# Overflow blocks of the expert stage: row gather issued one block ahead on the Pool queue, with the Pool loop's fences and the stage-end waits revised

A Trainium2 kernel in raw Bass, reviewed for correctness before it was run.

## The reference

~~~python
import math, functools
import jax, jax.numpy as jnp
from jax import lax
import numpy as np
D_MODEL = 1024
BATCH = 1
SEQ = 128
DEPTH = 2
DEC_BATCH = 1
DEC_SEQ = 256
PAST_LEN = 128
GRID_W = 64
Q_BLOCK = 128
EPS = 1e-6
ROPE_THETA = 10000.0
N_EVEN = (DEPTH + 1) // 2
N_ODD = DEPTH // 2
N_MOD = 6
HY_DIM = D_MODEL // 2
HY_ORDER = 2
FILT_EMB = 33
FILT_BANDS = (FILT_EMB - 1) // 2
FILT_HIDDEN = 64
HY_MIN_DECAY = math.log(1e-2) / 1.5
HY_MAX_DECAY = math.log(1e-2) / 0.3
GQA_HEADS = 8
GQA_KV_HEADS = 2
GQA_HEAD_DIM = 64
GQA_Q = GQA_HEADS * GQA_HEAD_DIM
GQA_KV = GQA_KV_HEADS * GQA_HEAD_DIM
EVEN_IN = (HY_ORDER + 1) * HY_DIM + GQA_Q + 2 * GQA_KV
EVEN_OUT = HY_DIM + GQA_Q
MLA_HEADS = 16
MLA_NOPE_DIM = 64
MLA_ROPE_DIM = 32
MLA_QK_DIM = MLA_NOPE_DIM + MLA_ROPE_DIM
MLA_V_DIM = 64
MLA_Q_RANK = 256
MLA_KV_RANK = 128
ODD_IN = MLA_Q_RANK + MLA_KV_RANK + MLA_ROPE_DIM
ODD_OUT = MLA_HEADS * MLA_V_DIM
N_EXPERTS = 16
N_GROUPS = 4
EXPERTS_PER_GROUP = N_EXPERTS // N_GROUPS
TOP_K = 2
D_EXPERT = 256
kernel_name = 'hybrid_diffusion_hyena_gqa_mla_moe_step'
def _rmsnorm(x, g):
    xf = x.astype(jnp.float32)
    y = xf * lax.rsqrt(jnp.mean(xf * xf, axis=-1, keepdims=True) + EPS)
    return (y * g.astype(jnp.float32)).astype(x.dtype)
def _grid_positions(n):
    rows = n // GRID_W
    row = jnp.repeat(jnp.arange(rows, dtype=jnp.int32), GRID_W)
    col = jnp.tile(jnp.arange(GRID_W, dtype=jnp.int32), rows)
    return row, col
def _rope_axis(x, pos):
    npair = x.shape[-1] // 2
    freqs = ROPE_THETA ** (-jnp.arange(npair, dtype=jnp.float32) / npair)
    ang = pos.astype(jnp.float32)[:, None] * freqs[None, :]
    cos = jnp.cos(ang)[None, :, None, :]
    sin = jnp.sin(ang)[None, :, None, :]
    xf = x.astype(jnp.float32)
    x1, x2 = xf[..., :npair], xf[..., npair:]
    return jnp.concatenate([x1 * cos - x2 * sin, x2 * cos + x1 * sin], axis=-1).astype(x.dtype)
def _rope_2d(x):
    row, col = _grid_positions(x.shape[1])
    half = x.shape[-1] // 2
    return jnp.concatenate([_rope_axis(x[..., :half], row), _rope_axis(x[..., half:], col)], axis=-1)
def _rope_tail(x, n_pass):
    return jnp.concatenate([x[..., :n_pass], _rope_2d(x[..., n_pass:])], axis=-1)
def _attend(q, k, v):
    b, lq, h, dh = q.shape
    hkv = k.shape[2]
    grp = h // hkv
    nb = lq // Q_BLOCK
    qb = q.reshape(b, nb, Q_BLOCK, hkv, grp, dh).transpose(1, 0, 2, 3, 4, 5)
    kf = k.astype(jnp.float32)
    vf = v.astype(jnp.float32)
    scale = dh ** -0.5
    def one_block(qblk):
        s = jnp.einsum('bqkgd,bskd->bkgqs', qblk.astype(jnp.float32), kf) * scale
        p = jax.nn.softmax(s, axis=-1)
        return jnp.einsum('bkgqs,bskd->bqkgd', p, vf)
    o = lax.map(one_block, qb)
    o = o.transpose(1, 0, 2, 3, 4, 5).reshape(b, lq, h, v.shape[-1])
    return o.astype(q.dtype)
def _short_conv3(u, w, b):
    zero = jnp.zeros_like(u[:, :1])
    prev = jnp.concatenate([zero, u[:, :-1]], axis=1)
    nxt = jnp.concatenate([u[:, 1:], zero], axis=1)
    return w[0] * prev + w[1] * u + w[2] * nxt + b
def _hyena_spectrum(n, w1, b1, w2, b2, w3, b3, freq):
    f32 = jnp.float32
    t01 = jnp.linspace(0.0, 1.0, n, dtype=f32)
    w = (2.0 * math.pi / n) * jnp.arange(n, dtype=f32)
    bands = jnp.linspace(1e-4, FILT_BANDS - 1, FILT_BANDS, dtype=f32)
    z = jnp.concatenate([t01[:, None], jnp.cos(w[:, None] * bands[None, :]),
                         -jnp.sin(w[:, None] * bands[None, :])], axis=-1)
    fr = freq.astype(f32)
    h = jnp.sin(fr * (z @ w1.astype(f32) + b1.astype(f32)))
    h = jnp.sin(fr * (h @ w2.astype(f32) + b2.astype(f32)))
    h = (h @ w3.astype(f32) + b3.astype(f32)).reshape(n, HY_ORDER, 2, HY_DIM)
    deltas = jnp.abs(jnp.linspace(HY_MIN_DECAY, HY_MAX_DECAY, HY_DIM, dtype=f32))
    h = h * jnp.exp(-t01[:, None] * deltas[None, :])[:, None, None, :]
    h_fwd, h_bwd = h[:, :, 0], h[:, :, 1]
    filt2n = jnp.concatenate([h_fwd, jnp.zeros((1, HY_ORDER, HY_DIM), f32), h_bwd[:0:-1]], axis=0)
    filt2n = filt2n * lax.rsqrt(jnp.sum(filt2n * filt2n, axis=0, keepdims=True) + EPS)
    return jnp.fft.rfft(filt2n, axis=0)
def _hyena(u, conv_w, conv_b, spec, bias):
    n = u.shape[1]
    uc = _short_conv3(u, conv_w, conv_b)
    v, x1, x2 = jnp.split(uc, HY_ORDER + 1, axis=-1)
    def long_conv(z, spec_o, b_o):
        zf = z.astype(jnp.float32)
        y = jnp.fft.irfft(jnp.fft.rfft(zf, n=2 * n, axis=1) * spec_o[None], n=2 * n, axis=1)[:, :n]
        return y + b_o.astype(jnp.float32) * zf
    z = x1.astype(jnp.float32) * long_conv(v, spec[:, 0], bias[0])
    z = x2.astype(jnp.float32) * long_conv(z, spec[:, 1], bias[1])
    return z.astype(u.dtype)
def _moe(h, router_w, router_bias, w_gate, w_up, w_down):
    b, n, d = h.shape
    x = h.reshape(b * n, d)
    scores = jax.nn.sigmoid(jnp.dot(x.astype(jnp.float32), router_w.astype(jnp.float32)))
    sel = scores + router_bias.astype(jnp.float32)
    group_score = jnp.sum(lax.top_k(sel.reshape(-1, N_GROUPS, EXPERTS_PER_GROUP), TOP_K)[0], axis=-1)
    g_best = jnp.argmax(group_score, axis=-1)
    in_group = (jnp.arange(N_EXPERTS) // EXPERTS_PER_GROUP)[None, :] == g_best[:, None]
    _, idx = lax.top_k(jnp.where(in_group, sel, -jnp.inf), TOP_K)
    wsel = jnp.take_along_axis(scores, idx, axis=-1)
    wsel = wsel / jnp.sum(wsel, axis=-1, keepdims=True)
    gates = jnp.sum(jax.nn.one_hot(idx, N_EXPERTS, dtype=jnp.float32) * wsel[..., None], axis=1)
    a = jnp.einsum('td,edf->tef', x, w_gate)
    up = jnp.einsum('td,edf->tef', x, w_up)
    mid = jax.nn.silu(a) * up * gates[:, :, None].astype(x.dtype)
    y = jnp.einsum('tef,efd->td', mid, w_down)
    return y.reshape(b, n, d)
def setup_inputs(seed: int = 0) -> dict:
    key = jax.random.key(seed)
    ks = iter(jax.random.split(key, 64))
    def nrm(shape, scale=1.0):
        return jax.random.normal(next(ks), shape, jnp.float32) * scale
    def gain(shape):
        return 1.0 + nrm(shape, 0.02)
    return {
        'x_prompt': nrm((BATCH, SEQ, D_MODEL)),
        'x_sample': nrm((DEC_BATCH, DEC_SEQ, D_MODEL)),
        'cache_gqa_k': nrm((DEC_BATCH, N_EVEN, PAST_LEN, GQA_KV_HEADS, GQA_HEAD_DIM)),
        'cache_gqa_v': nrm((DEC_BATCH, N_EVEN, PAST_LEN, GQA_KV_HEADS, GQA_HEAD_DIM)),
        'cache_mla_ckv': nrm((DEC_BATCH, N_ODD, PAST_LEN, MLA_KV_RANK)),
        'cache_mla_krope': nrm((DEC_BATCH, N_ODD, PAST_LEN, MLA_ROPE_DIM)),
        'c': nrm((DEC_BATCH, D_MODEL)),
        'c_ctx': nrm((D_MODEL,)),
        'norm_mix': gain((DEPTH, D_MODEL)),
        'norm_ffn': gain((DEPTH, D_MODEL)),
        'w_mod': nrm((DEPTH, D_MODEL, N_MOD * D_MODEL), 0.5 * D_MODEL ** -0.5),
        'b_mod': nrm((DEPTH, N_MOD * D_MODEL), 0.02),
        'ev_w_in': nrm((N_EVEN, D_MODEL, EVEN_IN), D_MODEL ** -0.5),
        'ev_conv_w': nrm((N_EVEN, 3, (HY_ORDER + 1) * HY_DIM), 0.5),
        'ev_conv_b': nrm((N_EVEN, (HY_ORDER + 1) * HY_DIM), 0.02),
        'ev_filt_w1': nrm((N_EVEN, FILT_EMB, FILT_HIDDEN), FILT_EMB ** -0.5),
        'ev_filt_b1': nrm((N_EVEN, FILT_HIDDEN), 0.02),
        'ev_filt_w2': nrm((N_EVEN, FILT_HIDDEN, FILT_HIDDEN), FILT_HIDDEN ** -0.5),
        'ev_filt_b2': nrm((N_EVEN, FILT_HIDDEN), 0.02),
        'ev_filt_w3': nrm((N_EVEN, FILT_HIDDEN, HY_ORDER * 2 * HY_DIM), FILT_HIDDEN ** -0.5),
        'ev_filt_b3': nrm((N_EVEN, HY_ORDER * 2 * HY_DIM), 0.02),
        'ev_filt_freq': gain((N_EVEN, FILT_HIDDEN)),
        'ev_hy_bias': nrm((N_EVEN, HY_ORDER, HY_DIM), 0.5),
        'ev_q_norm': gain((N_EVEN, GQA_HEAD_DIM)),
        'ev_k_norm': gain((N_EVEN, GQA_HEAD_DIM)),
        'ev_w_out': nrm((N_EVEN, EVEN_OUT, D_MODEL), EVEN_OUT ** -0.5),
        'od_w_in': nrm((N_ODD, D_MODEL, ODD_IN), D_MODEL ** -0.5),
        'od_q_lora_norm': gain((N_ODD, MLA_Q_RANK)),
        'od_kv_lora_norm': gain((N_ODD, MLA_KV_RANK)),
        'od_w_uq': nrm((N_ODD, MLA_Q_RANK, MLA_HEADS * MLA_QK_DIM), MLA_Q_RANK ** -0.5),
        'od_w_ukv': nrm((N_ODD, MLA_KV_RANK, MLA_HEADS * (MLA_NOPE_DIM + MLA_V_DIM)), MLA_KV_RANK ** -0.5),
        'od_q_norm': gain((N_ODD, MLA_QK_DIM)),
        'od_k_norm': gain((N_ODD, MLA_QK_DIM)),
        'od_w_out': nrm((N_ODD, ODD_OUT, D_MODEL), ODD_OUT ** -0.5),
        'router_w': nrm((D_MODEL, N_EXPERTS), D_MODEL ** -0.5),
        'router_bias': nrm((N_EXPERTS,), 0.01),
        'moe_w_gate': nrm((DEPTH, N_EXPERTS, D_MODEL, D_EXPERT), D_MODEL ** -0.5),
        'moe_w_up': nrm((DEPTH, N_EXPERTS, D_MODEL, D_EXPERT), D_MODEL ** -0.5),
        'moe_w_down': nrm((DEPTH, N_EXPERTS, D_EXPERT, D_MODEL), D_EXPERT ** -0.5),
    }
def reference(x_prompt, x_sample, cache_gqa_k, cache_gqa_v, cache_mla_ckv, cache_mla_krope, c,
              c_ctx, norm_mix, norm_ffn, w_mod, b_mod,
              ev_w_in, ev_conv_w, ev_conv_b, ev_filt_w1, ev_filt_b1, ev_filt_w2, ev_filt_b2,
              ev_filt_w3, ev_filt_b3, ev_filt_freq, ev_hy_bias, ev_q_norm, ev_k_norm, ev_w_out,
              od_w_in, od_q_lora_norm, od_kv_lora_norm, od_w_uq, od_w_ukv, od_q_norm, od_k_norm, od_w_out,
              router_w, router_bias, moe_w_gate, moe_w_up, moe_w_down):
    def modulation(cond, l):
        return jax.nn.silu(cond) @ w_mod[l] + b_mod[l]
    def even_mixer(h, i, ctx_k=None, ctx_v=None):
        b, n, _ = h.shape
        u = h @ ev_w_in[i]
        s0 = (HY_ORDER + 1) * HY_DIM
        u_hy, q, k, v = jnp.split(u, [s0, s0 + GQA_Q, s0 + GQA_Q + GQA_KV], axis=-1)
        spec = _hyena_spectrum(n, ev_filt_w1[i], ev_filt_b1[i], ev_filt_w2[i], ev_filt_b2[i],
                               ev_filt_w3[i], ev_filt_b3[i], ev_filt_freq[i])
        y_hy = _hyena(u_hy, ev_conv_w[i], ev_conv_b[i], spec, ev_hy_bias[i])
        q = _rmsnorm(q.reshape(b, n, GQA_HEADS, GQA_HEAD_DIM), ev_q_norm[i])
        k = _rmsnorm(k.reshape(b, n, GQA_KV_HEADS, GQA_HEAD_DIM), ev_k_norm[i])
        v = v.reshape(b, n, GQA_KV_HEADS, GQA_HEAD_DIM)
        if ctx_k is None:
            o = _attend(q, k, v)
        else:
            q = _rope_2d(q)
            k = _rope_2d(k)
            o = _attend(q, jnp.concatenate([ctx_k, k], axis=1), jnp.concatenate([ctx_v, v], axis=1))
        y = jnp.concatenate([y_hy, o.reshape(b, n, GQA_Q)], axis=-1) @ ev_w_out[i]
        return y, (k, v)
    def mla_kv(c_kv, k_rope, i):
        b, n, _ = c_kv.shape
        kv = (c_kv @ od_w_ukv[i]).reshape(b, n, MLA_HEADS, MLA_NOPE_DIM + MLA_V_DIM)
        k_nope, v = jnp.split(kv, [MLA_NOPE_DIM], axis=-1)
        k_pe = jnp.broadcast_to(k_rope[:, :, None, :], (b, n, MLA_HEADS, MLA_ROPE_DIM))
        k = _rmsnorm(jnp.concatenate([k_nope, k_pe], axis=-1), od_k_norm[i])
        return k, v
    def odd_mixer(h, i, ctx_ckv=None, ctx_krope=None):
        b, n, _ = h.shape
        u = h @ od_w_in[i]
        c_q, c_kv, k_rope = jnp.split(u, [MLA_Q_RANK, MLA_Q_RANK + MLA_KV_RANK], axis=-1)
        c_q = _rmsnorm(c_q, od_q_lora_norm[i])
        c_kv = _rmsnorm(c_kv, od_kv_lora_norm[i])
        q = _rmsnorm((c_q @ od_w_uq[i]).reshape(b, n, MLA_HEADS, MLA_QK_DIM), od_q_norm[i])
        k, v = mla_kv(c_kv, k_rope, i)
        if ctx_ckv is not None:
            q = _rope_tail(q, MLA_NOPE_DIM)
            k = _rope_tail(k, MLA_NOPE_DIM)
            k_c, v_c = mla_kv(ctx_ckv, ctx_krope, i)
            k = jnp.concatenate([k_c, k], axis=1)
            v = jnp.concatenate([v_c, v], axis=1)
        o = _attend(q, k, v)
        return o.reshape(b, n, ODD_OUT) @ od_w_out[i], (c_kv, k_rope)
    def layer(x, l, mod, mixer):
        sh1, sc1, g1, sh2, sc2, g2 = jnp.split(mod, N_MOD, axis=-1)
        y, aux = mixer(_rmsnorm(x, norm_mix[l]) * (1.0 + sc1) + sh1)
        x = x + g1 * y
        h = _rmsnorm(x, norm_ffn[l]) * (1.0 + sc2) + sh2
        x = x + g2 * _moe(h, router_w, router_bias, moe_w_gate[l], moe_w_up[l], moe_w_down[l])
        return x, aux
    xc = x_prompt
    st_k, st_v, st_ckv, st_kr = [], [], [], []
    for l in range(DEPTH):
        i = l // 2
        mod = modulation(c_ctx, l)
        if l % 2 == 0:
            xc, (k_c, v_c) = layer(xc, l, mod, functools.partial(even_mixer, i=i))
            st_k.append(k_c)
            st_v.append(v_c)
        else:
            xc, (ckv_c, kr_c) = layer(xc, l, mod, functools.partial(odd_mixer, i=i))
            st_ckv.append(ckv_c)
            st_kr.append(kr_c)
    y_prompt = xc
    state_gqa_k = jnp.stack(st_k, axis=1)
    state_gqa_v = jnp.stack(st_v, axis=1)
    state_mla_ckv = jnp.stack(st_ckv, axis=1)
    state_mla_krope = jnp.stack(st_kr, axis=1)
    xs = x_sample
    for l in range(DEPTH):
        i = l // 2
        mod = modulation(c, l)[:, None, :]
        if l % 2 == 0:
            mixer = functools.partial(even_mixer, i=i, ctx_k=cache_gqa_k[:, i], ctx_v=cache_gqa_v[:, i])
        else:
            mixer = functools.partial(odd_mixer, i=i, ctx_ckv=cache_mla_ckv[:, i], ctx_krope=cache_mla_krope[:, i])
        xs, _ = layer(xs, l, mod, mixer)
    y_sample = xs
    return (y_prompt, y_sample, state_gqa_k, state_gqa_v, state_mla_ckv, state_mla_krope)
_drawn_inputs = setup_inputs
def setup_inputs(seed=0):
    import zlib
    import numpy as np
    out = dict(_drawn_inputs(seed))
    spreads = {}
    factors = {'cache_gqa_v': 3.049,
     'cache_mla_ckv': 2.74,
     'cache_mla_krope': 7.827,
     'ev_filt_freq': 3.438,
     'ev_q_norm': 8.0,
     'od_q_lora_norm': 8.0,
     'od_kv_lora_norm': 2.849,
     'od_q_norm': 4.945,
     'od_k_norm': 8.0}
    for name, (base, spread) in spreads.items():
        noise = np.random.default_rng([zlib.crc32(name.encode()), seed]).standard_normal(out[name].shape)
        drawn = base * np.exp(spread * noise) if base else spread * noise
        out[name] = __import__('jax').numpy.asarray(drawn.astype(out[name].dtype))
    for name, factor in factors.items():
        out[name] = (out[name] * factor).astype(out[name].dtype)
    return out
~~~

## The kernel before

This version passed the check below.

Parts that the change does not touch are left out, as marked.

~~~python
import math
from contextlib import ExitStack
import numpy as np
import concourse.bass as bass
from concourse import mybir
F32 = mybir.dt.float32
ALU = mybir.AluOpType
ACT = mybir.ActivationFunctionType
AXX = mybir.AxisListType.X
P = 128
D = 1024
KT = D // P
NPR, NSA, PAST = 128, 256, 128
T = NPR + NSA
NT = T // P
GRP = [0, 1, 1]
EPS = 1e-6
HY = D // 2
NCH = HY // P
HID, EMB = 64, 33
QH, KVH, HD = 8, 2, 64
MH, NOPE, ROPE, VD = 16, 64, 32, 64
QK = NOPE + ROPE
QR, KVR = 256, 128
ODD_IN = QR + KVR + ROPE
HG = 4
NE, DE, NG, EPG = 16, 256, 4, 4
GRID_W = 64
RING = 9
PIECE = 2048
HALF = 64
NPAIR = NE // 2
NOVER = 11
NO_ROW = 4096
NMAIN = NE * HALF
NEARLY, CYCLES = 6, 3
EXPERT_ORDER = [(e, kind) for n in range(NE + 1) for e, kind in ((n, 0), (n, 1), (n - 1, 2)) if 0 <= e < NE]
EARLY = {}
# ... lines 39 to 41 left out
OVER_SLOT = (0, 1, 4)
TWO_PI_A = 6.28125
TWO_PI_B = float(np.float32(np.round((2 * math.pi - TWO_PI_A) * 2**20) / 2**20))
TWO_PI_C = float(2 * math.pi - TWO_PI_A - TWO_PI_B)
ROUNDER = 1.5 * 2.0**23
SIN_MAX = 3.1415925
# ... lines 48 to 50 left out
CHUNKS = {
# ... lines 52 to 57 left out
MOVED = [chunk for where in CHUNKS for chunk in CHUNKS[where] if chunk[1] not in (G1, G2)]
MODA_ORDER = [(0, 0), (0, 1), (1, 0), (1, 1)]
MLA_NORM_STEPS = 7
MLA_NORM_AT = {0: 0, 1: 1, 2: 2, 3: 3, 5: 4, 6: 5, 7: 6}
MLA_AHEAD = 3
MLA_PAIRS = [(0, 0), (0, 1), (1, 0), (2, 0), (1, 1), (2, 1)]
MLA_KEYS = (3, 1, 2)
NPAIRS = NT * QH // 2
SUMS_AT, VALUES_AT, JOIN_AT = {5: 0, 9: 1, 13: 2}, {6: 0, 10: 1}, {7: 0, 11: 1}
XT_BANKS, GU_BANKS, MT_BANKS, Y_BANKS = (0, 1), (2, 3), (4, 5), (6, 7)
def shape_constants():
# ... lines 69 to 71 left out
    c["slots"] = np.tile(np.arange(P), (P, 1))
# ... lines 73 to 76 left out
    c["tables"] = np.concatenate([np.tile(np.concatenate([below, i - 3, i - 2, 2 * (e // 2), [0, HALF]]), (P, 1)),
# ... lines 78 to 142 left out
def build_step(nc, d, o):
    y_prompt, y_sample, st_k, st_v, st_ckv, st_kr = o
    NHG = MH // HG
    B = Banks()
    BANK_M = [6, 7]
# ... lines 148 to 290 left out
    with ExitStack() as ctx:
        def sb(name, *shape):
            return ctx.enter_context(nc.sbuf_tensor(name, list(shape), F32))
        def sem(name):
            return ctx.enter_context(nc.semaphore(name))
# ... lines 296 to 315 left out
        meta = ctx.enter_context(nc.sbuf_tensor("meta", [1, 2, 2 + NOVER], mybir.dt.int32))
        rows_in = ctx.enter_context(nc.sbuf_tensor("rows_in", [P, 2 * NPAIR], mybir.dt.int32))
        rows_over = ctx.enter_context(nc.sbuf_tensor("rows_over", [P, NOVER + 2], mybir.dt.int32))
        row_now = ctx.enter_context(nc.sbuf_tensor("row_now", [P, 1], mybir.dt.int32))
# ... lines 320 to 333 left out
        h_rows = [nc.dram_tensor(f"h_rows{l}", [T, D], F32, kind="Internal").ap() for l in range(2)]
        mod_rows = nc.dram_tensor("mod_rows", [len(MOVED), KT, 512], F32, kind="Internal").ap()
        y_rows = nc.dram_tensor("y_rows", [2 * T, D], F32, kind="Internal").ap()
# ... lines 337 to 366 left out
        H = view(0, 2, 2, NT, HY)
# ... lines 368 to 383 left out
        Y = view(13312, NT, 2, HY)
# ... lines 385 to 428 left out
        xg = [spare[:, t, :] for t in range(NT)] + [htok[:, t, :] for t in range(NT)] + [spare[:, t, :] for t in range(2)]
        xg_over = spare[:, 2, :]
        other_row = {"start": hT[:, :, :].rearrange("p a b -> p (a b)")[:, 0:512], "gqa": view(6144, 512),
                     "ffn0": view(3840, 512), "mla": view(19508, 512), "ffn1": view(3840, 512)}
# ... lines 433 to 436 left out
        ps = [ctx.enter_context(nc.psum_tensor(f"ps{b}", [P, 512], F32)) for b in range(8)]
# ... lines 438 to 470 left out
        h_stored = sem("h_stored")
        gathered = [sem(f"gathered{c}") for c in range(NPAIR)]
        early_full = [sem(f"early_full{i}") for i in range(NEARLY)]
        early_used = sem("early_used")
        over_done, over_stored = per_layer("over_done"), per_layer("over_stored")
        over_gathered, row_ready = per_layer("over_gathered"), per_layer("row_ready")
        over_full = [per_layer(f"over_full{k}") for k in "ABC"]
        over_free = per_layer("over_free")
        xt_full = [per_layer("xt_full_a"), per_layer("xt_full_d")]
        xt_read = [per_layer("xt_read_a"), per_layer("xt_read_d")]
        gu_full, silu_ready, mid_ready = per_layer("gu_full"), per_layer("silu_ready"), per_layer("mid_ready")
# ... lines 482 to 513 left out
        def rope(eng, v, tbl, ra, rb, heads, width):
# ... lines 515 to 519 left out
            for part in range(2):
                s = sin[:, :, part, :].unsqueeze(1).broadcast_to([P, heads, 2, c])
                eng.tensor_tensor(split(rb)[:, :, :, part, :], split(v)[:, :, :, 1 - part, :], s, ALU.mult)
            eng.drain()
            return eng.tensor_tensor(v, ra, rb, ALU.add)
        def mla_column(i, r):
# ... lines 526 to 536 left out
        LOADS = {"in_cond": 2, "in_x": 2, "in_mod": 2, "in_filt": 4, "in_filt2": 2, "in_filt3": 5, "in_bias": 6,  "in_mla_w": 3, "in_dft": 8, "in_attn": 6, "in_mla": 9}
# ... lines 538 to 541 left out
        def _(sp):
# ... lines 543 to 568 left out
            def send_over(l):
                nb = blocks_of(sp, l)
                with sp.Fori(0, nb) as b:
                    expert = sp.value_load(meta[0:1, l, bass.ds(b + 1, 1)], min_val=0, max_val=NE - 1)
                    for kh in range(2):
                        if kh == 0:
# ... lines 575 to 577 left out
                        for w, which in enumerate(("moe_w_gate", "moe_w_up")):
                            src = d[which][l][bass.ds(expert, 1), :, :].rearrange("e (p j) n -> p (e j) n", j=KT)[:, 4 * kh:4 * kh + 4, :]
                            dst = early_w[:, OVER_SLOT[kh], 4 * DE * w:4 * DE * (w + 1)].rearrange("p (j n) -> p j n", n=DE)
                            sp.dma_start(dst, src).then_inc(over_full[kh][l], 16)
                    sp.wait_ge(over_done[l], b + 1)
                    src = d["moe_w_down"][l][bass.ds(expert, 1), :, :].rearrange("e (j p) n -> p (e j) n", p=P)
                    sp.dma_start(early_w[:, OVER_SLOT[2], :].rearrange("p (j n) -> p j n", n=D), src).then_inc(over_full[2][l], 16)
                return nb
            def rows_back(l, nb):
                sp.wait_ge(y_stored[0][l], 16 * (NPAIR // 2))
                sp.wait_ge(y_stored[1][l], 16 * (NPAIR // 2 - 1))
                sp.wait_ge(over_stored[l], nb * 16 + 16)
                for t in range(NT):
                    sp.dma_start(y_of[1][:, t, :], y_rows[T + P * t:T + P * t + P, :]).then_inc(y_back[t], 16)
            for i, entry in enumerate(pieces):
# ... lines 593 to 595 left out
                if i == at["after0"]:
                    nb = send_over(0)
                if i == at["in1.1"] + 1:
                    rows_back(0, nb)
                    for t in range(NT):
                        sp.wait_ge(y_back[t], 32)
# ... lines 602 to 628 left out
        def _(pool):
# ... lines 630 to 652 left out
                if v in (G1, G2):
                    return
                n = MOVED.index((l, v, half))
                pool.wait_ge(mod_out[n % 2], 16 * (n // 2 + 1))
                if n >= 2:
                    pool.wait_ge(mod_moved[n % 2], 16 * (n // 2))
                pool.dma_start(moved(where, l, v, half).rearrange("p (r j) -> p r j", j=KT),
                               mod_rows[n].rearrange("r (p j) -> p r j", j=KT)).then_inc(mod_moved[n % 2], 16)
            for i in range(len(CHUNKS["start"])):
                move_row("start", i)
            pool.wait_ge(qk_ready, 1)
            pool.dma_start(st_k[0, 0].rearrange("t h e -> t (h e)"), qkv[:, 0, QH * HD:QH * HD + KVH * HD]).then_inc(stored, 16)
            pool.dma_start(st_v[0, 0].rearrange("t h e -> t (h e)"), qkv[:, 0, QH * HD + KVH * HD:]).then_inc(stored, 16)
            pool.wait_ge(qk_ready, NT)
            for i in range(len(CHUNKS["gqa"])):
                move_row("gqa", i)
            for l in range(2):
                for t in range(NT):
                    for q in range(2):
                        drained_wait(pool, f"hN{l}.{t}", q)
                load(pool, in_route, before, d["before"])
                load(pool, in_route, slots, d["slots"])
                load(pool, in_route, ids[:, :, :], d["ids"].rearrange("p (k i) -> p k i", k=2))
                for t in range(NT):
                    for q in range(2):
                        drained_wait(pool, f"htok{l}.{t}", q)
                    pool.dma_start(h_rows[l][P * t:P * t + P, :], htok[:, t, :]).then_inc(h_stored, 16)
                pool.wait_ge(h_stored, 16 * NT * (l + 1))
                pool.drain()
                pool.wait_ge(rows_ready, l + 1)
                for c in range(NPAIR):
                    if c >= 2 * NT:
                        pool.wait_ge(xt_full[1][l], c - 2 * NT + 1)
                    pool.indirect_dma_start(xg[c], None, h_rows[l], bass.IndirectOffsetOnAxis(ap=rows_in[:, c:c + 1], axis=0), bounds_check=T - 1, oob_is_err=False).then_inc(
                        gathered[c], 16)
                def scatter(c):
                    for half in range(2):
                        pool.wait_ge(y_read[half][l], 2 * c + 2)
                    pool.indirect_dma_start(y_rows, bass.IndirectOffsetOnAxis(ap=rows_in[:, NPAIR + c:NPAIR + c + 1], axis=0), ysb[:, c % 2, :], None,
                                            bounds_check=2 * T - 1, oob_is_err=False).then_inc(over_stored[l] if c == NPAIR - 1 else y_stored[c % 2][l], 16)
                for c in range(3):
                    scatter(c)
                pool.wait_ge(over_rows[l], 1)
                pool.wait_ge(xt_full[1][l], 3)
                pool.indirect_dma_start(xg_over, None, h_rows[l], bass.IndirectOffsetOnAxis(ap=rows_over[:, 0:1], axis=0), bounds_check=T - 1, oob_is_err=False).then_inc(
                    over_gathered[l], 16)
                for c in range(3, NPAIR):
                    scatter(c)
                nb = blocks_of(pool, l)
                with pool.Fori(0, nb) as b:
                    pool.wait_ge(row_ready[l], b + 1)
                    pool.wait_ge(xt_full[1][l], b + (NPAIR + 1))
                    pool.tensor_tensor(pool_mark[:, :], pool_mark[:, :], pool_mark[:, :], ALU.mult)
                    pool.indirect_dma_start(xg_over, None, h_rows[l], bass.IndirectOffsetOnAxis(ap=row_now[:, :], axis=0), bounds_check=T - 1, oob_is_err=False).then_inc(
                        over_gathered[l], 16)
                    pool.drain()
                    pool.wait_ge(over_done[l], b + 2)
                    pool.wait_ge(y_read[1][l], b + (NE + 1))
                    pool.tensor_tensor(pool_mark[:, :], pool_mark[:, :], pool_mark[:, :], ALU.mult)
                    pool.indirect_dma_start(y_rows, bass.IndirectOffsetOnAxis(ap=to_now[0:HALF, :], axis=0), ysb[0:HALF, 0, :], None,
                                            bounds_check=2 * T - 1, oob_is_err=False).then_inc(over_stored[l], 16)
                    pool.drain()
                pool.wait_ge(over_stored[l], nb * 16 + 16)
                pool.tensor_tensor(pool_mark[:, :], pool_mark[:, :], pool_mark[:, :], ALU.mult)
                pool.drain()
                if l == 1:
                    break
                load(pool, in_mla, ckv_c, d["cache_mla_ckv"][0, 0])
                load(pool, in_mla, kr_c, d["cache_mla_krope"][0, 0])
                load(pool, in_mla, lgain[:, 0:QR], d["od_q_lora_norm"][0].partition_broadcast(P))
                load(pool, in_mla, lgain[:, QR:QR + KVR], d["od_kv_lora_norm"][0].partition_broadcast(P))
                for which, name in enumerate(("od_q_norm", "od_k_norm")):
                    load(pool, in_mla, mgain[:, which, :], d[name][0, NOPE:QK].partition_broadcast(P))
                load(pool, in_mla, head_gain[:, 0:1], d["od_q_norm"].rearrange("a n -> n a"))
                load(pool, in_mla, head_gain[0:NOPE, 2:3], d["od_k_norm"][:, 0:NOPE].rearrange("a n -> n a"))
                load(pool, in_mla, ropem, d["rope_m"].rearrange("p (a b c) -> p a b c", b=2, c=ROPE))
                pool.wait_ge(lora_ready, 1)
                pool.dma_start(st_ckv[0, 0], um[:, 0, QR:QR + KVR]).then_inc(stored, 16)
                pool.dma_start(st_kr[0, 0], um[:, 0, QR + KVR:]).then_inc(stored, 16)
                for g in range(NHG):
                    pool.wait_ge(inv_root, g + 1)
                    flat = q4.rearrange("p t h e -> p (t h) e")
                    pool.tensor_tensor(flat, flat, statA[:, 1, 0:NT * HG].unsqueeze(2).broadcast_to([P, NT * HG, QK]), ALU.mult)
                    for t in range(1, NT):
                        pool.drain()
                        rope(pool, q4[:, t, :, NOPE:QK], qtab[:, t - 1, :, :], mrb[:, 0, :, :], mrb[:, 1, :, :], HG, ROPE)
                    pool.drain().then_inc(qk_turned, 1)
                    move_row("mla", MLA_AHEAD - 1 + g)
            pool.wait_ge(stored, 16 * 4)
        @block.tensor
        def _(pe):
            def claim(stage, i=0):
                b, n = B[stage, i]
                if n:
                    pe.wait_ge(drained[b], n)
                return ps[b]
            def fill_inc(ins, stage, i=0):
                ins.then_inc(filled[B[stage, i][0]], 1)
            def weights(name, shape):
                i = at[name]
                pe.wait_ge(piece_full[i % RING], goal[i])
                return ring_view(i, shape)
            due = [0, piece_used]
            def piece_end(count=1, signal=piece_used):
                due[:] = [due[0] + count, signal]
            def product(out, lhsT, rhs, carries=True, **kw):
                mm = pe.matmul(out, lhsT, rhs, **kw)
                if due[0] and carries:
# ... lines 761 to 774 left out
            def mod_product(where, i):
# ... lines 776 to 787 left out
                    if v in (G1, G2):
                        mm.then_inc(piece_used, 1)
                        loaded(pe, in_dft)
                        mm = product(bank[0:2, :], chunksel[:, l * 12 + 2 * v + half, :], bmod[:, :], start=False, stop=True)
                    fill_inc(mm, name)
                    if v in (G1, G2):
# ... lines 794 to 950 left out
            def experts(l):
# ... lines 952 to 954 left out
                def turn_in(src, n):
                    for half in range(2):
                        if n is not None:
                            pe.wait_ge(xt_read[half][l], n)
                        for q in range(4):
                            mm = pe.transpose(ps[XT_BANKS[half]][:, q * P:(q + 1) * P], src[:, (4 * half + q) * P:(4 * half + q + 1) * P], ident[:, :])
                        mm.then_inc(xt_full[half][l], 1)
                def gate_up(kh, bank, xT, w):
                    for q in range(4):
# ... lines 964 to 982 left out
                def main_turn(c):
                    if c < NPAIR:
                        pe.wait_ge(gathered[c], 16 * (l + 1))
                        turn_in(xg[c], c if c else None)
                    else:
                        pe.wait_ge(over_gathered[l], 16)
                        turn_in(xg_over, c)
                def expert_weights(e, kind, shape):
                    if (e, kind) in EARLY:
# ... lines 992 to 1042 left out
                pe.wait_ge(y_read[0][l], NE - 1)
                nb = blocks_of(pe, l)
                with pe.Fori(0, nb) as b:
                    for half in range(2):
                        pe.wait_ge(xt_read[half][l], b + (NPAIR + 1))
                    pe.wait_ge(mid_ready[l], b + NE)
                    for kh in range(2):
                        pe.wait_ge(over_full[kh][l], b * 32 + 32)
                        mm = gate_up(kh, ps[GU_BANKS[0]], xgT[:, 0, :, 0:HALF], four(early_w[:, OVER_SLOT[kh], :]))
                        mm.then_inc(gu_full[l] if kh else over_free[l], 1)
                    pe.wait_ge(over_gathered[l], b * 16 + 32)
                    turn_in(xg_over, None)
                    pe.wait_ge(mt_read[l], b + NE)
                    turn_mid(0, b + (NE + 1))
# ... lines 1057 to 1062 left out
            def moe(l):
# ... lines 1064 to 1081 left out
                pe.wait_ge(plan_sums, l + 1)
                product(bank[:, 0:48], before, both, start=True, stop=False)
                product(bank[:, 16:48], onesr, both[:, 0:32], start=False, stop=False)
                product(bank[:, 32:48], onesr, both[:, 0:16], start=False, stop=True)
                for t in range(NT):
                    mm = product(bank[:, 48:64], onesr, both[:, 16 * t:16 * t + 16], start=t == 0, stop=t == NT - 1)
# ... lines 1088 to 1091 left out
                for i in range(2 * NT):
                    mm = product(bank[:, 0:2 * NPAIR], hit[:, i, :], row_table[:, 2 * NPAIR * i:2 * NPAIR * i + 2 * NPAIR], start=i == 0, stop=i == 2 * NT - 1)
                fill_inc(mm, f"idx{l}")
                mod_select(f"ffn{l}", 1)
# ... lines 1096 to 1109 left out
            def filters(od):
                for t in range(NT):
                    for r in range(2):
                        bank = claim(f"filt3.{od}", 2 * t + r)
                        mm = product(bank[:, :], hidden[:, t * P:(t + 1) * P], w3[:, 2 * od + r, :], carries=False, start=True, stop=True)
                        fill_inc(mm, f"filt3.{od}", 2 * t + r)
            def energies(od):
# ... lines 1117 to 1130 left out
            bank = claim("filt2")
            mm = product(bank[0:HID, 0:T], filtc[:, 3:3 + HID], hidden[0:HID, :], carries=False, start=True, stop=True)
            fill_inc(mm, "filt2")
            mod_step("start", 1)
# ... lines 1135 to 1181 left out
            for od in range(2):
# ... lines 1183 to 1188 left out
                for ft in range(NT):
                    for r in range(2):
                        i = 2 * ft + r
                        bank = claim(f"fwd{od}", i)
                        if ft == 0:
                            mm = product(bank[:, :], dftp[:, r, :], vtok[:, 0, :], carries=False, start=True, stop=True)
                        else:
                            for k in range(2):
# ... lines 1197 to 1326 left out
        def _(act):
# ... lines 1328 to 1424 left out
            def experts(l):
# ... lines 1426 to 1430 left out
                    act.activation(midT[:, e % 2, :], ps[MT_BANKS[e % 2]][:, 0:P], ACT.Copy).then_inc(mt_read[l], 1)
                def result(dst, e, done):
                    act.activation(dst, ps[Y_BANKS[e % 2]][0:HALF, :], ACT.Copy).then_inc(done[l], 1)
                def main_turned(e):
                    act.wait_ge(mt_full[l], e + 1)
                    if e >= 2:
                        act.wait_ge(y_full[l], e - 1)
                    turned(e)
                def main_result(e):
                    c, row = e // 2, HALF * (e % 2)
                    act.wait_ge(y_full[l], e + 1)
                    if c >= 2:
                        act.wait_ge(y_stored[c % 2][l], 16 * (c // 2))
                    result(ysb[row:row + HALF, c % 2, 0:512], e, y_read[0])
                act.wait_ge(xt_full[0][l], 1)
                rows_copy(xgT[:, 0, 0:4, :], P)
                for e in range(NE):
                    if e:
                        main_turned(e - 1)
                    act.wait_ge(gu_full[l], e + 1)
                    if e >= 2:
                        act.wait_ge(mid_ready[l], e - 1)
                    silu(e)
                    if e % 2 == 0:
                        c = e // 2 + 1
                        act.wait_ge(xt_full[0][l], c + 1)
                        rows_copy(xgT[:, c % 2, 0:4, :], P)
                    if e:
                        main_result(e - 1)
                main_turned(NE - 1)
                main_result(NE - 1)
                nb = blocks_of(act, l)
                with act.Fori(0, nb) as b:
                    act.wait_ge(gu_full[l], b + (NE + 1))
                    act.wait_ge(mid_ready[l], b + NE)
                    silu(0)
                    act.wait_ge(xt_full[0][l], b + (NPAIR + 2))
                    rows_copy(xgT[:, 0, 0:4, 0:HALF], HALF)
                    act.wait_ge(mt_full[l], b + (NE + 1))
                    act.wait_ge(y_full[l], b + NE)
                    turned(0)
                    act.wait_ge(y_full[l], b + (NE + 1))
                    act.wait_ge(y_stored[0][l], 16 * (NPAIR // 2))
                    act.wait_ge(over_stored[l], b * 16 + 16)
                    result(ysb[0:HALF, 0, 0:512], 0, over_done)
                act.wait_ge(y_stored[1][l], 16 * (NPAIR // 2 - 1))
                act.wait_ge(over_stored[l], nb * 16 + 16)
                for t in range(NT):
                    act.dma_start(y_of[0][:, t, :], y_rows[P * t:P * t + P, :]).then_inc(y_back[t], 16)
            def scale_first(l, t):
                act.wait_ge(y_back[t], 32 * (l + 1))
                act.activation(y_of[0][:, t, :], y_of[0][:, t, :], ACT.Copy, scale=gates[:, t, 0:1]).then_inc(y_scaled, 1)
            def next_norm(t):
                act.wait_ge(x_done, t + 1)
                norm_tile(2, t)
            def token_rows(l, t):
                for q in range(2):
                    copy_out(f"htok{l}.{t}", q, htok[:, t, q * 512:q * 512 + 512], bank_of(f"htok{l}.{t}", q)[:, :])
            def moe(l):
                act.wait_ge(moda_ready, MODA_ORDER.index((l, 1)) + 1)
                for t in range(NT):
                    act.wait_ge(x_mixed, 2 * NT * l + NT + t + 1)
                    norm_tile(2 * l + 1, t)
                    if t < 2:
                        modulate_tile(l, 1, t, f"hN{l}.{t}", 0)
                    if t == 1:
                        token_rows(l, 0)
                modulate_tile(l, 1, 2, f"hN{l}.2", 0)
                mod_row(f"ffn{l}", 0)
                token_rows(l, 1)
                copy_out(f"router{l}", 0, scores, bank_of(f"router{l}")[:, 0:NT * NE], func=ACT.Sigmoid)
                token_rows(l, 2)
                mod_row(f"ffn{l}", 1)
                for i in range(2):
                    mod_gate(f"ffn{l}", i)
                experts(l)
            for i in range(2):
                act.wait_ge(sin_arg, i + 1)
                act.activation(hidden[0:HID, :], hidden[0:HID, :], ACT.Sin).then_inc(sin_done, 1)
                mod_step("start", i)
            def filter_squares(od, t):
                act.wait_ge(sum_ready, od * NT + t + 1)
                if od:
                    filled_wait(act, "energy0", min(t, 1))
                act.activation(filt[:, t, 0, :], sqd, ACT.Copy)
                act.activation(sqs[:, t, 0, :], sqd, ACT.Square)
                act.activation(sqs[:, t, 1, :], filt[:, t, 1, :], ACT.Square)
                act.drain().then_inc(esq_ready, 1)
            def energy_roots(od):
                for g in range(2):
                    act.wait_ge(eroot, 2 * od + g + 1)
                    act.activation(esc[:, g, :], esc[:, g, :], ACT.Sqrt).then_inc(escale_ready, 1)
            def heads_copy(q):
# ... lines 1524 to 1583 left out
            for t in range(NT):
                copy_out("um", t, um[:, t, :], bank_of("um", t)[:, 0:ODD_IN])
                act.drain()
                act.activation(junk[:, t, 0:QR], um[:, t, 0:QR], ACT.Square, accum_out=statA[:, 0, t:t + 1])
                ins = act.activation(junk[:, t, QR:QR + KVR], um[:, t, QR:QR + KVR], ACT.Square, accum_out=statA[:, 0, NT + t:NT + t + 1])
# ... lines 1589 to 1621 left out
        def _(dve):
            def settle():
                dve.drain()
            def bank_of(stage, i=0):
                return ps[B[stage, i][0]]
            def mod_step(where, i):
# ... lines 1628 to 1642 left out
                A = modA[:, l, which, :, :]
# ... lines 1644 to 1738 left out
            def mla_norm(g, step):
# ... lines 1740 to 1766 left out
                else:
                    shape = [P, NT + 1, HG, ROPE]
                    dve.tensor_tensor(k4[:, :, :, NOPE:QK], kp.unsqueeze(2).broadcast_to(shape), by_key(1).unsqueeze(3).broadcast_to(shape), ALU.mult)
                    dve.drain().then_inc(qk_ready, 1)
            def mla_tables():
                key_rope = um[:, :, QR + KVR:ODD_IN]
# ... lines 1773 to 1853 left out
            def plan_rows(l):
                bank = filled_wait(dve, f"rank{l}")
                ranks = by(bank[:, 0:48], NE)
                each = lambda table: table.unsqueeze(1).broadcast_to([P, NT, NE])
                dve.tensor_tensor(by(place_block[:, 0:48], 2), by(bank[:, 0:48], 2), row_base.unsqueeze(1).broadcast_to([P, NT * NPAIR, 2]), ALU.add)
                dve.scalar_tensor_tensor(out=by(place_block[:, 48:96], NE), in0=ranks, scalar=float(HALF), in1=each(pair_base), op0=ALU.is_ge, op1=ALU.add)
                settle()
# ... lines 1861 to 1868 left out
                tabs = pair_ids.rearrange("p (m t c) -> p m t c", m=2, t=NT)
                dve.tensor_tensor(tabs, pair_base[:, 0::2].unsqueeze(1).unsqueeze(1).broadcast_to([P, 2, NT, NPAIR]), block.unsqueeze(3).broadcast_to([P, 2, NT, NPAIR]), ALU.is_equal)
                dve.wait_ge(in_route, 48 * (l + 1))
                dve.tensor_tensor(hit.rearrange("p (m t) c -> p m t c", m=2), slots.unsqueeze(1).unsqueeze(1).broadcast_to([P, 2, NT, P]),
                                  place.unsqueeze(3).broadcast_to([P, 2, NT, P]), ALU.is_equal)
                settle()
                dve.tensor_tensor(row_table[:, 0:4 * NT * NPAIR].rearrange("p (i k c) -> p k i c", k=2, c=NPAIR), by(pair_ids, NPAIR).unsqueeze(1).broadcast_to([P, 2, 2 * NT, NPAIR]),
                                  ids[:, :, :].unsqueeze(3).broadcast_to([P, 2, 2 * NT, NPAIR]), ALU.mult)
                dve.drain().then_inc(hit_ready, 1)
                bank = filled_wait(dve, f"idx{l}")
                drain_inc(dve.tensor_scalar(rows_in[:, :], bank[:, 0:2 * NPAIR], float(NO_ROW), None, ALU.add), f"idx{l}")
                dve.drain().then_inc(rows_ready, 1)
            ranks, size = plan[:, 1080:1128], plan[:, 1128:1144]
            ends = [plan[:, 1144:1168], plan[:, 1168:1192]]
# ... lines 1883 to 1946 left out
            def plan_over(l):
# ... lines 1948 to 1953 left out
                dve.tensor_tensor(row_table[:, 0:4 * NT * NOVER].rearrange("p (i k c) -> p k i c", k=2, c=NOVER), tabs.unsqueeze(1).broadcast_to([P, 2, n, NOVER]),
                                  ids[:, :, :].unsqueeze(3).broadcast_to([P, 2, n, NOVER]), ALU.mult)
                dve.drain().then_inc(over_hit[l], 1)
            def over_lists(l):
                dve.wait_ge(over_idx[l], 1)
                dve.tensor_scalar(rows_over[0:HALF, 0:NOVER], ps[MT_BANKS[0]][0:HALF, 256:256 + NOVER], float(NO_ROW), None, ALU.add)
                dve.tensor_scalar(rows_to[0:HALF, :], ps[MT_BANKS[0]][0:HALF, 256 + NOVER:256 + 2 * NOVER], float(NO_ROW), None, ALU.add)
                dve.drain().then_inc(over_rows[l], 1)
                dve.tensor_copy(row_now[:, :], rows_over[:, 1:2]).then_inc(row_ready[l], 1)
            def experts(l):
                def rows_copy(dst, rows):
# ... lines 1965 to 1969 left out
                def main_result(e):
                    c, row = e // 2, HALF * (e % 2)
                    dve.wait_ge(y_full[l], e + 1)
                    if c >= 2:
                        dve.wait_ge(y_stored[c % 2][l], 16 * (c // 2))
                    result(ysb[row:row + HALF, c % 2, 512:], e)
                dve.wait_ge(xt_full[1][l], 1)
                rows_copy(xgT[:, 0, 4:8, :], P)
                for e in range(NE):
                    dve.wait_ge(silu_ready[l], e + 1)
                    if e >= 2:
                        dve.wait_ge(mt_full[l], e - 1)
                    middle(e)
                    if e % 2 == 0:
                        c = e // 2 + 1
                        dve.wait_ge(xt_full[1][l], c + 1)
                        rows_copy(xgT[:, c % 2, 4:8, :], P)
                    if e:
                        main_result(e - 1)
                    if e == 0:
                        plan_gates(l)
                    if e == 1:
                        plan_ends(l)
                    if e == 2:
                        plan_blocks(l)
                    if e == 3:
                        plan_places(l)
                    if e == 4:
                        plan_over(l)
                    if e == 7:
                        over_lists(l)
                main_result(NE - 1)
                nb = blocks_of(dve, l)
                with dve.Fori(0, nb) as b:
                    dve.wait_ge(silu_ready[l], b + (NE + 1))
                    dve.wait_ge(mt_full[l], b + NE)
                    middle(0)
                    dve.wait_ge(xt_full[1][l], b + (NPAIR + 2))
                    rows_copy(xgT[:, 0, 4:8, 0:HALF], HALF)
                    dve.tensor_copy(row_now[:, :], rows_over[:, bass.ds(b + 2, 1)]).then_inc(row_ready[l], 1)
                    dve.wait_ge(y_full[l], b + (NE + 1))
                    dve.wait_ge(y_stored[0][l], 16 * (NPAIR // 2))
                    dve.wait_ge(over_stored[l], b * 16 + 16)
                    dve.tensor_copy(to_now[0:HALF, :], rows_to[0:HALF, bass.ds(b, 1)])
                    settle()
                    result(ysb[0:HALF, 0, 512:], 0)
                for h2 in range(2):
                    for c in range(2):
                        drained_wait(dve, f"modsel{l}.{G2}.{h2}", c)
            def join(l, t, part):
                ya, yb = y_of[0][:, t, :], y_of[1][:, t, :]
                settle()
                if part == 0:
                    dve.wait_ge(y_back[t], 32 * (l + 1))
                    dve.wait_ge(y_scaled, NT * l + t + 1)
                    dve.scalar_tensor_tensor(out=ya, in0=yb, scalar=gates[:, t, 1:2], in1=ya, op0=ALU.mult, op1=ALU.add)
                elif part == 1:
                    dve.tensor_tensor(ya, ya, gb[:, GRP[t], :], ALU.mult)
                else:
                    dve.tensor_tensor(x[:, t, :], x[:, t, :], ya, ALU.add).then_inc(x_done, 1)
            def moe(l):
                for t in range(NT):
                    mix(l, t, 0)
                mix(l, 0, 1)
                norm_tile(2 * l + 1, 0)
                mix(l, 1, 1)
                modulate_tile(l, 1, 0, f"hN{l}.0", 1)
                norm_tile(2 * l + 1, 1)
                mix(l, 2, 1)
                modulate_tile(l, 1, 1, f"hN{l}.1", 1)
                norm_tile(2 * l + 1, 2)
                modulate_tile(l, 1, 2, f"hN{l}.2", 1)
                route(l)
                plan_rows(l)
                experts(l)
            dve.memset(hidden[HID:HID + 1, :], 1.0)
            dve.memset(onesm, 1.0)
            dve.drain().then_inc(ones_set, 1)
            hid = hidden[0:HID, :]
            loaded(dve, in_filt)
            for i in range(2):
                bank = filled_wait(dve, f"filt{i + 1}")
                if i:
                    loaded(dve, in_filt2)
                drain_inc(dve.tensor_scalar(hid, bank[0:HID, 0:T], filtc[:, i:i + 1], filtc[:, 2:3], ALU.add, ALU.mult), f"filt{i + 1}")
                settle()
                dve.tensor_scalar(turns, hid, 1.0 / (2 * math.pi), ROUNDER, ALU.mult, ALU.add)
                settle()
                dve.tensor_scalar(turns, turns, ROUNDER, None, ALU.subtract)
                for part in (TWO_PI_A, TWO_PI_B, TWO_PI_C):
                    settle()
                    dve.scalar_tensor_tensor(out=hid, in0=turns, scalar=-part, in1=hid, op0=ALU.mult, op1=ALU.add)
                settle()
# ... lines 2063 to 2080 left out
            def energies(od):
                for g in range(2):
                    bank = filled_wait(dve, f"energy{od}", g)
                    drain_inc(dve.tensor_scalar(esc[:, g, :], bank[:, :], 0.5, EPS, ALU.mult, ALU.add), f"energy{od}", g)
                    dve.drain().then_inc(eroot, 1)
            def spectrum(od):
                for g in range(2):
# ... lines 2088 to 2096 left out
                for ft in range(NT):
                    dve.tensor_tensor(H[:, od, 0, ft, :], H[:, od, 0, ft, :], hybias[:, od, :], ALU.add)
                dve.drain().then_inc(spec_done, 6)
            filters(0)
            norm(0)
# ... lines 2102 to 2108 left out
            drain_inc(dve.tensor_copy(convT[:, :, :], bank[:, 0:48].rearrange("p (a b) -> p a b", b=3 * NCH)), "convT")
            dve.drain().then_inc(conv_copied, 1)
            filters(1)
            energies(1)
# ... lines 2113 to 2116 left out
            QKH = QH + KVH
# ... lines 2118 to 2232 left out
_OUTS = [(1, NPR, D), (1, NSA, D), (1, 1, NPR, KVH, HD), (1, 1, NPR, KVH, HD), (1, 1, NPR, KVR), (1, 1, NPR, ROPE)]
def kernel(**inputs):
    import concourse.bacc as _bacc
    from concourse.bass_utils import run_bass_kernel_spmd as _run
    nc = _bacc.Bacc("TRN2", target_bir_lowering=False, num_devices=1)
    arrays, dram = {}, {}
    for name, a in list(inputs.items()) + list(shape_constants().items()):
        a = np.ascontiguousarray(a)
        arrays[f"in_{name}_dram"] = a
        dram[name] = nc.dram_tensor(f"in_{name}_dram", a.shape, mybir.dt.from_np(a.dtype), kind="ExternalInput").ap()
    outs = [nc.dram_tensor(f"out_{i}_dram", shape, F32, kind="ExternalOutput").ap() for i, shape in enumerate(_OUTS)]
# ... lines 2244 to 2247 left out
~~~

## The change

The rows of an overflow block are gathered into `xg_over` one trip earlier. Block 1 is requested before the last main scatter, and trip `b` of the Pool loop then requests block `b + 2`, so the tensor engine finds its rows already loaded. The loop body on Pool is lightened by dropping its drains, since semaphores carry the data order. One more gather now runs per layer than the tensor engine consumes, so ACT and DVE wait for it at the end of the stage.

~~~diff
--- before.py
+++ after.py
@@ -695,24 +695,27 @@
                 pool.wait_ge(over_rows[l], 1)
                 pool.wait_ge(xt_full[1][l], 3)
                 pool.indirect_dma_start(xg_over, None, h_rows[l], bass.IndirectOffsetOnAxis(ap=rows_over[:, 0:1], axis=0), bounds_check=T - 1, oob_is_err=False).then_inc(
                     over_gathered[l], 16)
-                for c in range(3, NPAIR):
+                for c in range(3, NPAIR - 1):
                     scatter(c)
+                pool.wait_ge(row_ready[l], 1)
+                pool.wait_ge(xt_full[1][l], NPAIR + 1)
+                pool.indirect_dma_start(xg_over, None, h_rows[l], bass.IndirectOffsetOnAxis(ap=row_now[:, :], axis=0), bounds_check=T - 1, oob_is_err=False).then_inc(
+                    over_gathered[l], 16)
+                scatter(NPAIR - 1)
                 nb = blocks_of(pool, l)
                 with pool.Fori(0, nb) as b:
-                    pool.wait_ge(row_ready[l], b + 1)
-                    pool.wait_ge(xt_full[1][l], b + (NPAIR + 1))
+                    pool.wait_ge(row_ready[l], b + 2)
+                    pool.wait_ge(xt_full[1][l], b + (NPAIR + 2))
                     pool.tensor_tensor(pool_mark[:, :], pool_mark[:, :], pool_mark[:, :], ALU.mult)
                     pool.indirect_dma_start(xg_over, None, h_rows[l], bass.IndirectOffsetOnAxis(ap=row_now[:, :], axis=0), bounds_check=T - 1, oob_is_err=False).then_inc(
                         over_gathered[l], 16)
-                    pool.drain()
                     pool.wait_ge(over_done[l], b + 2)
                     pool.wait_ge(y_read[1][l], b + (NE + 1))
                     pool.tensor_tensor(pool_mark[:, :], pool_mark[:, :], pool_mark[:, :], ALU.mult)
                     pool.indirect_dma_start(y_rows, bass.IndirectOffsetOnAxis(ap=to_now[0:HALF, :], axis=0), ysb[0:HALF, 0, :], None,
                                             bounds_check=2 * T - 1, oob_is_err=False).then_inc(over_stored[l], 16)
-                    pool.drain()
                 pool.wait_ge(over_stored[l], nb * 16 + 16)
                 pool.tensor_tensor(pool_mark[:, :], pool_mark[:, :], pool_mark[:, :], ALU.mult)
                 pool.drain()
                 if l == 1:
@@ -1473,8 +1476,9 @@
                     act.wait_ge(y_stored[0][l], 16 * (NPAIR // 2))
                     act.wait_ge(over_stored[l], b * 16 + 16)
                     result(ysb[0:HALF, 0, 0:512], 0, over_done)
                 act.wait_ge(y_stored[1][l], 16 * (NPAIR // 2 - 1))
+                act.wait_ge(over_gathered[l], nb * 16 + 32)
                 act.wait_ge(over_stored[l], nb * 16 + 16)
                 for t in range(NT):
                     act.dma_start(y_of[0][:, t, :], y_rows[P * t:P * t + P, :]).then_inc(y_back[t], 16)
             def scale_first(l, t):
@@ -2012,8 +2016,9 @@
                     dve.wait_ge(over_stored[l], b * 16 + 16)
                     dve.tensor_copy(to_now[0:HALF, :], rows_to[0:HALF, bass.ds(b, 1)])
                     settle()
                     result(ysb[0:HALF, 0, 512:], 0)
+                dve.wait_ge(over_gathered[l], nb * 16 + 32)
                 for h2 in range(2):
                     for c in range(2):
                         drained_wait(dve, f"modsel{l}.{G2}.{h2}", c)
             def join(l, t, part):
~~~

## The check

The check is the build for the chip, then a run in the instruction-level simulator with its race detector on. The run must end, and the outputs must be finite and agree with the reference within bounds. The ways it can end:

A. it passes
B. a data race: two accesses to the same memory (SBUF, PSUM or DRAM) that nothing orders, a PSUM bank conflict among them
C. a semaphore race: a wait that different increments can meet, or an increment or clear that is not ordered with a wait and can change what the wait sees
D. deadlock or hang: instructions wait on each other for ever, whether the build finds the cycle, the simulator stops, or the run times out
E. NaN or inf turns up in an output or on the way
F. wrong values: finite, but they differ from the reference by more than the check allows
G. a read of memory that was never written or still holds another tile's data, or an access out of bounds
H. the build refuses the kernel: no space, an operand or instruction that the hardware rules do not allow, or a check of the builder such as low-precision accumulation
I. the chip stops the program with an error

## The review, before the run

**`over_gathered` counts.** Gather 0 gives 16, the new gather before `scatter(NPAIR - 1)` gives 32, and trip `b` gives 16b + 48. PE in trip `b` waits for `b * 16 + 32`, which is the gather of block b+1. The next gather is issued only after `xt_full[1][l] >= b + (NPAIR + 2)`, which PE raises after passing that wait. So increments cannot mix. The total is 16(nb + 2), equal to `nb * 16 + 32` on ACT and DVE.

**`xg_over` reuse.** Block 1 overwrites block 0 after `xt_full[1][l] >= NPAIR + 1` = 9, the end of `main_turn(8)`. Block b+2 overwrites block b+1 after b + 10, PE's turn in trip b. Both are safe.

**`row_now`.** DVE writes column b+2 after `xt_full[1] >= b + 10`, which implies that the gather of block b+1 has landed. Pool's new wait `row_ready >= b + 2` matches the value after that copy, because `over_lists` raised it to 1. The highest column is nb + 1 ≤ 12 of 13, and the earlier version already copied that column. Slots with no token hold `NO_ROW`, which is out of bounds and skipped.

**Deadlock.** `scatter(6)` needs `y_read >= 14`. ACT and DVE give that at e = 14, after they have seen `xt_full >= 9`, so the new wait before `scatter(7)` adds no cycle. In trip b, Pool's gather needs PE's turn and DVE's copy of the same trip. Neither needs scatter b. No cycle.

**The surplus gather at the end.** The tensor engine does not consume it. ACT waits for it before loading `y_of[0]`, and DVE waits too. SP's `rows_back` does not wait, and it loads `y_of[1]`. That is safe if `y_of[1]` does not cover `spare[:, 2, :]`. The definition of `y_of` is not shown. Pool's `in_mla` loads have no wait on `over_gathered` either, but the `pool.drain()` after the loop stands before them. They already run beside the `y_of` loads, so they should lie elsewhere.

**`ysb`, `to_now`, `y_rows`.** The scatter waits `over_done >= b + 2` and `y_read[1] >= b + 17`. Writers wait `over_stored >= b * 16 + 16`. These are unchanged and still correct.

**`pool_mark` and the removed drains.** This place deserves the least trust. `pool.tensor_tensor(pool_mark[:, :], pool_mark[:, :], pool_mark[:, :], ALU.mult)` reads and writes the same bytes, twice per trip and once after the loop. Before, a `pool.drain()` stood between every two of them. Now none stands inside the loop, nor between the loop's last multiply and the one after it.

Semaphores do not fill the gap. The first multiply of trip b is followed by gather b+2. The second waits for `over_done` and `y_read`, which come from block b's arithmetic and depend only on earlier gathers. The next trip's `row_ready` and `xt_full` waits do not depend on the second multiply either. The final wait on `over_stored` observes a DMA, and the multiply itself carries no increment.

Only program order on Pool remains. Elsewhere this kernel does not rely on it: `rope` drains before its last add, and the MLA loop calls `pool.drain()` before each `rope` that reuses `mrb`. With nb = 1 there are already two unordered pairs on `pool_mark`. The value is never used, so outputs would stay correct, but a race detector judges accesses. On the chip each Q7 core takes instructions in order on its own partitions (the Trainium skill, "GPSIMD Engine Reference"). A detector that credits that would let the change pass. 768 assignments over 16 experts of capacity 64 make some overflow likely.

**Numerics, shapes, PSUM.** No arithmetic, operand shape or bank changes.

Chances: A 0.34, B 0.54, C 0.04, D 0.03, E 0.01, F 0.01, G 0.01, H 0.01, I 0.01.

Forecast: B

## The result

The version failed with a data race.

~~~text
RaceCondition: Single-core race (core 0)
READ(pool_mark) without proper synchronization with prior op WRITE(pool_mark) which is Pool instruction #66, but this READ is only synchronized with Pool instructions through #46.
Prior Instruction I-761 :  PL TensorTensor wait:S[xt_full_d0]>=R[Pool_tmp_758] out=[dt.float32@pool_mark_set:[[2, 1], [1, 2]]] in=[dt.float32@pool_mark_set:[[2, 1], [1, 2]], dt.float32@pool_mark_set:[[2, 1], [1, 2]]] op=AluOpType.mult 
Current Instruction I-769 :  PL TensorTensor wait:S[y_read_d0]>=R[Pool_tmp_766] out=[dt.float32@pool_mark_set:[[2, 1], [1, 2]]] in=[dt.float32@pool_mark_set:[[2, 1], [1, 2]], dt.float32@pool_mark_set:[[2, 1], [1, 2]]] op=AluOpType.mult 
~~~

## The repair

A later version passed the same check. Against the failing version:

~~~diff
--- before.py
+++ after.py
@@ -701,28 +701,29 @@
                 pool.wait_ge(row_ready[l], 1)
                 pool.wait_ge(xt_full[1][l], NPAIR + 1)
                 pool.indirect_dma_start(xg_over, None, h_rows[l], bass.IndirectOffsetOnAxis(ap=row_now[:, :], axis=0), bounds_check=T - 1, oob_is_err=False).then_inc(
                     over_gathered[l], 16)
                 scatter(NPAIR - 1)
                 nb = blocks_of(pool, l)
                 with pool.Fori(0, nb) as b:
                     pool.wait_ge(row_ready[l], b + 2)
                     pool.wait_ge(xt_full[1][l], b + (NPAIR + 2))
-                    pool.tensor_tensor(pool_mark[:, :], pool_mark[:, :], pool_mark[:, :], ALU.mult)
+                    pool.tensor_tensor(pool_mark[:, 0:1], pool_mark[:, 0:1], pool_mark[:, 0:1], ALU.mult)
                     pool.indirect_dma_start(xg_over, None, h_rows[l], bass.IndirectOffsetOnAxis(ap=row_now[:, :], axis=0), bounds_check=T - 1, oob_is_err=False).then_inc(
                         over_gathered[l], 16)
+                    pool.drain()
                     pool.wait_ge(over_done[l], b + 2)
                     pool.wait_ge(y_read[1][l], b + (NE + 1))
-                    pool.tensor_tensor(pool_mark[:, :], pool_mark[:, :], pool_mark[:, :], ALU.mult)
+                    pool.tensor_tensor(pool_mark[:, 1:2], pool_mark[:, 1:2], pool_mark[:, 1:2], ALU.mult)
                     pool.indirect_dma_start(y_rows, bass.IndirectOffsetOnAxis(ap=to_now[0:HALF, :], axis=0), ysb[0:HALF, 0, :], None,
                                             bounds_check=2 * T - 1, oob_is_err=False).then_inc(over_stored[l], 16)
                 pool.wait_ge(over_stored[l], nb * 16 + 16)
-                pool.tensor_tensor(pool_mark[:, :], pool_mark[:, :], pool_mark[:, :], ALU.mult)
+                pool.tensor_tensor(pool_mark[:, 0:1], pool_mark[:, 0:1], pool_mark[:, 0:1], ALU.mult)
                 pool.drain()
                 if l == 1:
                     break
                 load(pool, in_mla, ckv_c, d["cache_mla_ckv"][0, 0])
                 load(pool, in_mla, kr_c, d["cache_mla_krope"][0, 0])
                 load(pool, in_mla, lgain[:, 0:QR], d["od_q_lora_norm"][0].partition_broadcast(P))
                 load(pool, in_mla, lgain[:, QR:QR + KVR], d["od_kv_lora_norm"][0].partition_broadcast(P))
                 for which, name in enumerate(("od_q_norm", "od_k_norm")):
                     load(pool, in_mla, mgain[:, which, :], d[name][0, NOPE:QK].partition_broadcast(P))
@@ -2011,19 +2012,18 @@
                     dve.wait_ge(xt_full[1][l], b + (NPAIR + 2))
                     rows_copy(xgT[:, 0, 4:8, 0:HALF], HALF)
                     dve.tensor_copy(row_now[:, :], rows_over[:, bass.ds(b + 2, 1)]).then_inc(row_ready[l], 1)
                     dve.wait_ge(y_full[l], b + (NE + 1))
                     dve.wait_ge(y_stored[0][l], 16 * (NPAIR // 2))
                     dve.wait_ge(over_stored[l], b * 16 + 16)
                     dve.tensor_copy(to_now[0:HALF, :], rows_to[0:HALF, bass.ds(b, 1)])
                     settle()
                     result(ysb[0:HALF, 0, 512:], 0)
-                dve.wait_ge(over_gathered[l], nb * 16 + 32)
                 for h2 in range(2):
                     for c in range(2):
                         drained_wait(dve, f"modsel{l}.{G2}.{h2}", c)
             def join(l, t, part):
                 ya, yb = y_of[0][:, t, :], y_of[1][:, t, :]
                 settle()
                 if part == 0:
                     dve.wait_ge(y_back[t], 32 * (l + 1))
                     dve.wait_ge(y_scaled, NT * l + t + 1)
~~~

## Which parts matter

Each of these was run through the same check:

- only the part of the repair at lines 710 to 715 (from `pool.tensor_tensor(pool_mark[:, :], pool_mark[:, :], pool_mark[:, :], `) of the failing version: failed with a data race, as before
- only the part of the repair at lines 719 to 719 (from `pool.tensor_tensor(pool_mark[:, :], pool_mark[:, :], pool_mark[:, :], `) of the failing version: failed with a data race, as before
- only the part of the repair at lines 2020 to 2020 (from `dve.wait_ge(over_gathered[l], nb * 16 + 32)`) of the failing version: failed with a data race, as before
- the repair without its part at lines 710 to 715 (from `pool.tensor_tensor(pool_mark[:, :], pool_mark[:, :], pool_mark[:, :], `) of the failing version: failed with a data race, as before
- the repair without its part at lines 719 to 719 (from `pool.tensor_tensor(pool_mark[:, :], pool_mark[:, :], pool_mark[:, :], `) of the failing version: failed with a data race, as before
- the repair without its part at lines 2020 to 2020 (from `dve.wait_ge(over_gathered[l], nb * 16 + 32)`) of the failing version: passed the check

## Why

The fault lies in Pool's overflow loop. Two statements of the form `pool.tensor_tensor(pool_mark[:, :], pool_mark[:, :], pool_mark[:, :], ALU.mult)` stand in each trip, and a third follows the loop. Each reads and writes the whole of `pool_mark`, which the message shows as one partition of two elements (`[[2, 1], [1, 2]]`).

In the passing version a `pool.drain()` stood after the gather and another after the scatter. Any two consecutive multiplies therefore had a drain between them. The change deleted both.

The message names the two multiplies of the loop. I-761 carries `wait:S[xt_full_d0]`, the wait in front of the first multiply. I-769 carries `wait:S[y_read_d0]`, the wait in front of the second. Only a gather and two semaphore waits stand between them in a trip.

The gather's completion raises `over_gathered`, and the multiply raises nothing. `over_done` and `y_read` come from ACT and DVE working on rows fetched by earlier gathers, so reaching them says nothing about the first multiply. The detector thus has Pool synchronised only through #46 when the second multiply reads what #66 wrote. The report also shows that the loop body ran.

Two more pairs were exposed in the same way: the second multiply against the first of the next trip, and the last second multiply against the one after the loop.

The repair splits the operand. The first multiply uses column `0:1`, the second uses `1:2`, and the one after the loop uses `0:1`. One drain returns, after the gather. The order is then: column 0, drain, column 1, next trip's column 0, drain, column 1.
- Within a layer, two uses of column 0 have the drain of the earlier use's trip between them; from layer to layer the `pool.drain()` after the loop stands between them.
- Two uses of column 1 have the drain of the later trip between them.
- The multiply after the loop touches only column 0, last used before the last trip's drain.

This is real ordering plus disjoint bytes, so it cures the conflict and does not merely hide it.

The runs of parts agree. Lines 710 to 715 (both loop multiplies and the drain) are necessary: without them the check fails. Line 719 is necessary too: while it still reads both columns, it meets the last column-1 write with no drain after it. Either alone fails. Line 2020, the removal of DVE's wait on `over_gathered`, has nothing to do with the fault: the repair without that part passed.

Within lines 710 to 715 the drain and the split were not tested apart. By the argument above, the drain with whole operands leaves the pair across trips open, and the split without the drain leaves each column unordered from trip to trip. Both are not run. Putting back both deleted drains with whole operands should also remove the race, as in the passing version; not run on the early gather.

The message does not print the trip. The printed lines do not show which instruction #46 is, nor which pair the failing partial runs reported.

## On a chip

Harm on a chip is unlikely: nothing printed outside these multiplies uses the value of `pool_mark`, and its one partition belongs to a single Q7 core, which by the Trainium skill's "GPSIMD Engine Reference" starts the next instruction only after finishing its share of the previous one. The stale reads which that page warns of concern partitions that a different core wrote. This is an inference from the page and the code; no chip run is shown.

## The review in hindsight

The forecast was right, and so was the cause. The deciding step was to ask of each deleted `pool.drain()` what else could order the accesses on its two sides. The review did this under "Semaphores do not fill the gap": `over_done` and `y_read` "come from block b's arithmetic and depend only on earlier gathers", and the multiply "itself carries no increment". The reported pair is the first one it described, the two multiplies around the gather.

It also named the multiply after the loop as exposed. The runs bear this out: the repair without line 719 still fails.

It left A at 0.34 because a detector might credit the program order of one Q7 core. The kernel's own drains, which the review cited around `rope` and `mrb`, were evidence against that, and this detector does not credit it.

Its open doubt about SP's `rows_back` not waiting for the surplus gather did not come true in this check. The repair leaves `rows_back` without that wait and passes. The repair also drops DVE's added wait and passes, so that wait was not needed for the check.

## What to carry to other kernels

When a drain is removed from a loop, list every buffer that the engine's own instructions touch on both sides of it, scratch operands whose value nobody uses included. A semaphore wait orders an earlier instruction of the same engine only if the awaited increment implies that instruction's completion; here neither the later DMA's completion nor the other engines' progress on older data did. Check the pair inside a trip, the pair across the back edge, and the pair from the last trip to the code after the loop. Here a fix that left the last one open still failed.
